# A change to a kernel

A Trainium2 kernel in raw Bass. Each change is traced through the code before it is run; then its result is given, and at the end why.

## The inputs

From the reference program:

~~~python
D_MODEL = 1024
BATCH = 1
SEQ = 256
DEPTH = 2
DEC_BATCH = 8
DEC_SEQ = 1
PAST_LEN = 2048
PAGE_SIZE = 128
N_MIXERS = 2
N_A = (DEPTH + 1) // 2
N_B = DEPTH // 2
GDN_HEADS = 8
GDN_DK = 128
GDN_DV = 128
CONV_W = 4
GDN_CHUNK = 64
GDN_CONV_DIM = GDN_HEADS * (2 * GDN_DK + GDN_DV)
GDN_PROJ = GDN_CONV_DIM + GDN_HEADS * GDN_DV + 2 * GDN_HEADS
ATT_HEADS = 8
KV_HEADS = 4
GROUP = ATT_HEADS // KV_HEADS
HEAD_DIM = D_MODEL // ATT_HEADS
ROT_DIM = HEAD_DIM // 4
ROPE_THETA = 500000.0
MOBA_BLOCK = 256
MOBA_TOPK = 3
Q_CHUNK = 16
ATT_PROJ = (ATT_HEADS + 2 * KV_HEADS) * HEAD_DIM
D_FF = 3584
N_EXPERTS = 8
TOP_K = 2
EPS = 1e-6
kernel_name = "hybrid_gdn_moba_decode_step"
~~~

The reference program's inputs, by name, type and shape:

~~~text
x_prompt: float32 [1, 256, 1024]
x_sample: float32 [8, 1, 1024]
state_conv: float32 [1, 8, 3, 3072]
state_delta: float32 [1, 8, 8, 128, 128]
cache_k: float32 [1, 160, 128, 4, 128]
cache_v: float32 [1, 160, 128, 4, 128]
page_table: int32 [8, 16]
norm_mix: float32 [2, 1024]
norm_ffn: float32 [2, 1024]
norm_final: float32 [1024]
gdn_w_in: float32 [1, 1024, 4112]
gdn_conv_w: float32 [1, 4, 3072]
gdn_a_log: float32 [1, 8]
gdn_dt_bias: float32 [1, 8]
gdn_o_norm: float32 [1, 128]
gdn_w_out: float32 [1, 1024, 1024]
att_w_in: float32 [1, 1024, 2048]
att_w_out: float32 [1, 1024, 1024]
ffn_w_gate: float32 [1, 1024, 3584]
ffn_w_up: float32 [1, 1024, 3584]
ffn_w_down: float32 [1, 3584, 1024]
moe_router: float32 [1, 1024, 8]
moe_w_gate: float32 [1, 8, 1024, 3584]
moe_w_up: float32 [1, 8, 1024, 3584]
moe_w_down: float32 [1, 8, 3584, 1024]
~~~

## The kernel

This version passes the check below. Parts that the changes do not touch are left out, as marked.

~~~python
from contextlib import ExitStack
import numpy as np
import concourse.bass as bass
from concourse import mybir
F32 = mybir.dt.float32
I32 = mybir.dt.int32
ALU = mybir.AluOpType
ACT = mybir.ActivationFunctionType
AX = mybir.AxisListType.X
P = 128
D = 1024
KT = D // P
NPR = 256
NS = 8
T = NPR + NS
TOK_TILES = ((0, P), (P, P), (NPR, NS))
H = 8
KVH = 4
DK = 128
CONV_W = 4
QKV = 3 * H
CH = 2
NI = CH * H
GRP = 4
NG = NI // GRP
LEVELS = 7
FT = 3584 // P
NE = 8
N_PAGES = 16
PAGE = 128
PPC = 8
BLOCKS = N_PAGES * PAGE // 256
TOPK = 3
ROT = 32
POS0 = N_PAGES * PAGE
SCALE = DK ** -0.5
EPS = 1e-6
BIG = 1e30
SLOTS = 8
SLOT = 4096
C_IN = 0
C_STATE = C_IN + 8
C_OUT = C_STATE + 2
C_GU = C_OUT + 2
C_DOWN = C_GU + FT // 2
C_AIN = C_DOWN + KT
C_K = C_AIN + 4
C_V = C_K + 2 * NS
C_AOUT = C_V + 2 * NS
C_MOE = C_AOUT + 2
MOE_CHUNKS = FT // 2 + KT
STORES = 6
assert C_MOE % SLOTS == 0
def fills_per_chunk(n):
    return 16 * (PPC if C_K <= n < C_AOUT else 1)
def full_value(n):
    return sum(fills_per_chunk(m) for m in range(n % SLOTS, n + 1, SLOTS))
def moe_fills(slot):
    return 16 * len(range(slot, MOE_CHUNKS, SLOTS))
CST = {}
_at = 0
for _name, _n in (("ident", P), ("ones", P), ("upper", P), ("causal", P), ("before", 64), ("eps", 2)):
    CST[_name] = (_at, _n)
    _at += _n
CST_N = _at
PRM = {}
_at = 0
for _name, _n in (("gain", 5 * KT), ("o_gain", 1), ("conv_w", QKV * CONV_W), ("a_log", H), ("dt_bias", H),
# ... lines 69 to 71 left out
PRM_N = _at
ROPE_N = ROT + 2 * T
def program(nc, x_in, cst_in, lmask_in, rope_in, prm_in, conv_in, table_in, gdn_in_w, state_in, gdn_out_w,
            ffn_gu, ffn_down, att_in_w, k_pages, v_pages, att_out_w, moe_gu, moe_down,
            y_out, convp_out, convs_out, deltap_out, deltas_out, kv_out):
    with ExitStack() as ctx:
        def sb(name, shape, dt=F32):
            return ctx.enter_context(nc.sbuf_tensor(name, shape, dt))
        def sem(name):
            return ctx.enter_context(nc.semaphore(name))
        ring = sb("ring", [P, SLOTS, SLOT])
        xT = sb("xT", [P, KT, T])
        hT = sb("hT", [P, KT, T])
        scr = sb("scr", [P, 48 * T])
        cst = sb("cst", [P, CST_N])
        prm = sb("prm", [P, PRM_N])
        conv_prev = sb("conv_prev", [P, QKV, CONV_W - 1, NS])
        raw = sb("raw", [P, 2, CONV_W - 1 + T])
        conv_last = sb("conv_last", [P, QKV, CONV_W - 1])
        conv_new = sb("conv_new", [P, QKV, NS])
        small = sb("small", [P, 768])
        table = sb("table", [1, NS * N_PAGES], I32)
        bank = [ctx.enter_context(nc.psum_tensor(f"bank{i}", [P, 512], F32))[:, :] for i in range(8)]
        def c_(name):
            a, n = CST[name]
            return cst[:, a:a + n]
        def p_(name):
            a, n = PRM[name]
            return prm[:, a:a + n]
        ident, ones, upper, causal = c_("ident"), c_("ones"), c_("upper"), c_("causal")
        before = c_("before").rearrange("p (i j) -> p i j", i=8)
        eps, eps_q = cst[:, CST["eps"][0]:CST["eps"][0] + 1], cst[:, CST["eps"][0] + 1:CST["eps"][0] + 2]
# ... lines 104 to 107 left out
        rms = raw[:, 0, CONV_W - 1:]
        def carve(base, at, *dims):
            n = int(np.prod(dims))
            v = base[:, at:at + n]
            if len(dims) == 2:
                v = v.rearrange("p (a b) -> p a b", b=dims[1])
            if len(dims) == 3:
                v = v.rearrange("p (a b c) -> p a b c", b=dims[1], c=dims[2])
            return v
# ... lines 117 to 121 left out
        core = ring[:, 4:8, :].rearrange("p s n -> p (s n)")
# ... lines 123 to 126 left out
        X = carve(core, 8192, NI, P)
        Z = carve(core, 10240, NI, P)
        Y = carve(core, 12288, NI, P)
# ... lines 130 to 138 left out
        sm_at = [0]
        def sm(*dims):
            v = carve(small, sm_at[0], *dims)
            sm_at[0] += int(np.prod(dims))
            return v
# ... lines 144 to 162 left out
        gate_b = carve(scr, FT * T, NE, T)
# ... lines 164 to 167 left out
        at = 16 * T + ROPE_N
# ... lines 169 to 193 left out
        den = carve(hflat, 1816, NS, H)
        bias_wide = scr[0:8, at - 1536:at - 512].rearrange("p (b n) -> p b n", b=8)
        r_at = FT * T + NE * T
        gate_d = carve(scr, r_at, NE, T)
        weighted = carve(scr, r_at + NE * T, 2, T)
        rl = sm(3, NE)
        rcmp = carve(scr, 0, 3 * NE, NE)
        req = carve(scr, 192, 3 * NE, NE)
        rrank = carve(scr, 384, 3, NE)
        rmax = carve(scr, 408, 3)
        rgate = carve(scr, 416, 3, NE)
        gT = scr[0:8, 448:448 + T]
        ring_full = [sem(f"ring_full{s}") for s in range(SLOTS)]
        x_loaded, prm_loaded, lmask_loaded, rope_loaded = sem("x_loaded"), sem("prm_loaded"), sem("lmask_loaded"), sem("rope_loaded")
        table_loaded = sem("table_loaded")
        stored = sem("stored")
        states_stored = sem("states_stored")
# ... lines 211 to 228 left out
            sem("sou"), sem("sout_ps"), sem("snew"))
        osq_done, osum, oroot, o_normed = sem("osq_done"), sem("osum"), sem("oroot"), sem("o_normed")
        outp, out_added = sem("outp"), sem("out_added")
        f_gate, f_up, f_silu, f_act, f_down, f_added = (sem(f"f_{n}") for n in ("gate", "up", "silu", "act", "down", "added"))
        m_gate, m_up, m_silu, m_act, m_down, m_added = (sem(f"m_{n}") for n in ("gate", "up", "silu", "act", "down", "added"))
        x_sum = sem("x_sum")
        aproj, aproj_sb, rot_ps, roped, v_ps, v_sb = sem("aproj"), sem("aproj_sb"), sem("rot_ps"), sem("roped"), sem("v_ps"), sem("v_sb")
        sc_ps, sc_max, sc_exp, p_sb, pT_ps, pT_sb, po_ps, po_sb = (
            sem("sc_ps"), sem("sc_max"), sem("sc_exp"), sem("p_sb"), sem("pT_ps"), sem("pT_sb"), sem("po_ps"), sem("po_sb"))
        k_read, l_sb, l_turned, st_red, st_turned, prod_done, lnew_ps, bias_done = (
            sem("k_read"), sem("l_sb"), sem("l_turned"), sem("st_red"), sem("st_turned"), sem("prod_done"), sem("lnew_ps"), sem("bias_done"))
        pn_arg, pn_exp, pnd_done, bias_ps, parg, pexp, den_ps, v_read, od_done = (
            sem("pn_arg"), sem("pn_exp"), sem("pnd_done"), sem("bias_ps"), sem("parg"), sem("pexp"), sem("den_ps"), sem("v_read"), sem("od_done"))
        aout, aout_added = sem("aout"), sem("aout_added")
        r_ps, r_arg, r_exp, r_gate, r_turned, r_diag, gb_ps, gb_sb = (
            sem("r_ps"), sem("r_arg"), sem("r_exp"), sem("r_gate"), sem("r_turned"), sem("r_diag"), sem("gb_ps"), sem("gb_sb"))
        mm = nc.tensor.matmul
        def tile4(n):
            return ring[:, n % SLOTS, :].rearrange("p (c k m) -> p c k m", c=4, k=KT)
        block = ctx.enter_context(nc.Block())
        @block.sync
        def _(sp):
# ... lines 251 to 272 left out
            def load(n, src, size=SLOT):
                slot_free(n)
                if 4 <= n - C_STATE < 8:
                    sp.wait_ge(core_done, 1)
                sp.dma_start(ring[:, n % SLOTS, 0:size], src).then_inc(ring_full[n % SLOTS], 16)
            for n in range(8):
                load(C_IN + n, gdn_in_w[n])
# ... lines 280 to 336 left out
        def _(pe):
            def arrived(n):
                pe.wait_ge(ring_full[n % SLOTS], full_value(n))
            def norm_sums(i):
                pe.wait_ge(squares, i + 1)
                for k in range(KT):
                    last = mm(bank[7][:, 0:T], ones, hT[:, k, :], start=(k == 0), stop=(k == KT - 1))
                last.then_inc(sum_sq, 1)
# ... lines 345 to 378 left out
            def turn(g, src):
                n = 2 * g + src
                if n >= 2:
                    pe.wait_ge(turned_sb, n - 1)
                for j in range(GRP):
                    i = GRP * g + j
                    c, h = i // H, i % H
                    last = nc.tensor.transpose(bank[6 + n % 2][:, P * j:P * (j + 1)],
                                               qkv[:, H * (1 + src) + h, P * c:P * (c + 1)], ident)
                last.then_inc(turned, 1)
# ... lines 389 to 517 left out
            def out_projection(first, src, src_ready, done, added):
                for d in range(KT):
                    if d % 4 == 0:
                        arrived(first + d // 4)
                    if d >= 4:
                        pe.wait_ge(added, d - 3)
                    for h in range(H):
                        if d == 0:
                            src_ready(h)
                        last = mm(bank[4 + d % 4][:, 0:T], tile4(first + d // 4)[:, d % 4, h, :], src[:, h, :],
                                  start=(h == 0), stop=(h == H - 1))
                    last.then_inc(done, 1)
            def o_ready(h):
                pe.wait_ge(o_normed, h + 1)
                if h == 0:
                    pe.wait_ge(o_sb, 4)
                    pe.wait_ge(s_sb, 4)
            out_projection(C_OUT, oT, o_ready, outp, out_added)
            def feed_forward(e, slot_of, wait_full, gate_s, up_s, act_s, down_s, added_s):
                for f in range(FT):
                    if f % 2 == 0:
                        wait_full(f // 2)
                    w = ring[:, slot_of(f // 2), :].rearrange("p (f u k m) -> p f u k m", f=2, u=2, k=KT)
                    pe.wait_ge(act_s, e * FT + f - 1) if not isinstance(e, int) or e * FT + f >= 2 else None
                    for u, s in ((0, gate_s), (1, up_s)):
                        for k in range(KT):
                            last = mm(bank[2 * (f % 2) + u][:, 0:T], w[:, f % 2, u, k, :], hT[:, k, :],
                                      start=(k == 0), stop=(k == KT - 1))
                        last.then_inc(s, 1)
                for d in range(KT):
                    wait_full(FT // 2 + d)
                    w = ring[:, slot_of(FT // 2 + d), 0:FT * P].rearrange("p (f m) -> p f m", m=P)
                    if not isinstance(e, int) or e * KT + d >= 3:
                        pe.wait_ge(added_s, e * KT + d - 2)
                    for f in range(FT):
                        if d == 0:
                            pe.wait_ge(act_s, e * FT + f + 1)
                        last = mm(bank[4 + d % 3][:, 0:T], w[:, f, :], aT[:, f, :], start=(f == 0), stop=(f == FT - 1))
                    last.then_inc(down_s, 1)
# ... lines 557 to 561 left out
            def rotate(c):
                pe.wait_ge(rope_loaded, 16)
                pe.wait_ge(aproj_sb, c + 1)
                if c >= 2:
                    pe.wait_ge(roped, c - 1)
                mm(bank[4 + c % 2][0:ROT, 0:T], rot_p, aq[:, c, :], start=True, stop=True).then_inc(rot_ps, 1)
# ... lines 568 to 586 left out
            def scores(h):
                if h >= 2:
                    pe.wait_ge(sc_max, h - 1)
                kv = 8 + h // 2
                mm(bank[h % 2][:, 0:P], aq[:, h, 0:P], aq[:, kv, 0:P], start=True, stop=True)
                mm(bank[h % 2][:, P:3 * P], aq[:, h, P:2 * P], aq[:, kv, 0:2 * P],
                   start=True, stop=True).then_inc(sc_ps, 1)
            def turn_probs(h):
                pe.wait_ge(p_sb, h + 1)
                if h >= 2:
                    pe.wait_ge(pT_sb, h - 1)
                for j in range(3):
                    last = nc.tensor.transpose(bank[2 + h % 2][:, P * j:P * (j + 1)], pr_s[:, h % 2, P * j:P * (j + 1)], ident)
                last.then_inc(pT_ps, 1)
            def values(h):
                pe.wait_ge(pT_sb, h + 1)
                pe.wait_ge(v_sb, 2)
                if h >= 2:
                    pe.wait_ge(po_sb, h - 1)
                b, kv = bank[4 + h % 2], h // 2
                mm(b[:, 0:P], v_tok[:, kv, :], pr_T[:, h % 2, 0:P], start=True, stop=True)
                mm(b[:, P:2 * P], v_tok[:, kv, :], pr_T[:, h % 2, P:2 * P], start=True, stop=False)
                mm(b[:, P:2 * P], v_tok[:, KVH + kv, :], pr_T[:, h % 2, 2 * P:3 * P],
                   start=False, stop=True).then_inc(po_ps, 1)
# ... lines 611 to 638 left out
            nc.tensor.transpose(bank[2][0:NS, 0:P], st_max, ident)
            nc.tensor.transpose(bank[2][0:NS, P:2 * P], st_sum, ident).then_inc(st_turned, 1)
            pe.wait_ge(bias_done, 1)
            pe.wait_ge(po_sb, H)
# ... lines 643 to 665 left out
            def att_ready(h):
                if h == 0:
                    pe.wait_ge(po_sb, H)
                    pe.wait_ge(od_done, 1)
# ... lines 670 to 673 left out
                for k in range(KT):
                    last = mm(bank[0][0:n, NE * i:NE * i + NE], hT[:, k, t0:t0 + n], router[:, k, :],
                              start=(k == 0), stop=(k == KT - 1))
            last.then_inc(r_ps, 1)
            pe.wait_ge(r_gate, 1)
            for i, (t0, n) in enumerate(TOK_TILES):
                last = nc.tensor.transpose(bank[1][0:NE, t0:t0 + n], rgate[0:n, i, :], ident[0:n, 0:n])
            last.then_inc(r_turned, 1)
            pe.wait_ge(r_diag, 1)
            for e in range(NE):
                if e >= 2:
                    pe.wait_ge(gb_sb, e - 1)
                mm(bank[2 + e % 2][:, 0:T], ones[0:NE, :], gate_d[0:NE, e, :], start=True, stop=True).then_inc(gb_ps, 1)
            pe.wait_ge(gb_sb, NE)
            def expert(e):
                def full(i):
                    s = i % SLOTS
                    pe.wait_ge(ring_full[s], e * moe_fills(s) + (full_value(C_MOE + s) + 16 * (i // SLOTS)))
                feed_forward(e, lambda i: i % SLOTS, full, m_gate, m_up, m_act, m_down, m_added)
            expert(0)
            with pe.Fori(1, NE) as e:
                expert(e)
            norm_sums(4)
        @block.scalar
        def _(act):
            steps = [0]
            def link(ins):
                steps[0] += 1
                ins.then_inc(act_link, 1)
                act.wait_ge(act_link, steps[0])
            A = nc.scalar.activation
            act.dma_start(xT[:, :, :], x_in).then_inc(x_loaded, 16)
            act.dma_start(cst[:, :], cst_in).then_inc(prm_loaded, 16)
            act.dma_start(prm[:, :], prm_in).then_inc(prm_loaded, 16)
# ... lines 708 to 710 left out
            def norm_root(i):
                act.wait_ge(sum_sq, i + 1)
                A(rms, bank[7][:, 0:T], ACT.Sqrt, bias=eps, scale=1.0 / D).then_inc(root, 1)
            act.wait_ge(consts_set, 1)
            norm_root(0)
            act.wait_ge(normed, KT)
            for c in range(QKV + 1):
                if c < QKV:
                    act.wait_ge(proj, c + 1)
                    if c >= 2:
                        act.wait_ge(conv_done, c - 1)
                        act.wait_ge(raw_saved, c - 1)
                    A(raw[:, c % 2, CONV_W - 1:], bank[c % 4][:, 0:T], ACT.Copy).then_inc(raw_ready, 1)
                if c >= 1:
                    act.wait_ge(conv_done, c)
                    A(qkv[:, c - 1, 0:NPR], qkv[:, c - 1, 0:NPR], ACT.Silu).then_inc(silu_done, 1)
            act.wait_ge(conv_s_done, 1)
            A(qkv[:, :, NPR:T], qkv[:, :, NPR:T], ACT.Silu).then_inc(silu_done, 1)
            for h in range(H):
                act.wait_ge(proj, QKV + h + 1)
                A(zT[:, h, :], bank[h % 4][:, 0:T], ACT.Silu).then_inc(z_ready, 1)
            for c in range(2 * H):
                act.wait_ge(qk_sum, c + 1)
                if c < H:
                    A(nrm[:, c, :], bank[c % 4][:, 0:T], ACT.Sqrt, bias=eps_q, scale=float(DK)).then_inc(qk_root, 1)
                else:
                    A(nrm[:, c, :], bank[c % 4][:, 0:T], ACT.Sqrt, bias=eps, scale=1.0).then_inc(qk_root, 1)
            act.wait_ge(gates_a, 1)
            A(beta, ba[:, :, 0:H], ACT.Exp, scale=-1.0)
            A(e_alog, p_("a_log"), ACT.Exp)
            link(A(t_exp, t_abs, ACT.Exp, scale=-1.0))
            A(t_exp, t_exp, ACT.Ln, bias=ones[:, 0:1]).then_inc(gates_e, 1)
            act.wait_ge(cum_sb, 1)
            A(neg_ecum, cum, ACT.Exp)
            A(e_end, e_end, ACT.Exp)
            A(ge_s[0:NS], gdec[0:NS, 2, :], ACT.Exp)
            A(to_end, to_end, ACT.Exp).then_inc(cum_exp, 1)
            def untuck(g):
                for src, dst in ((0, ktok), (1, vtok)):
                    n = 2 * g + src
                    act.wait_ge(turned, n + 1)
                    A(dst[:, GRP * g:GRP * (g + 1), :].rearrange("p i n -> p (i n)"), bank[6 + n % 2][:, :],
                      ACT.Copy).then_inc(turned_sb, 1)
            for g in range(NG):
                act.wait_ge(arg_done, g + 1)
                if g >= CH:
                    A(Y[:, GRP * (g - 2):GRP * (g - 1), :].rearrange("p i n -> p (i n)"), bank[0][:, :],
                      ACT.Exp).then_inc(ecum_row, 1)
                A(decT[:, g % 2, :], decT[:, g % 2, :], ACT.Exp).then_inc(dec_exp, 1)
                untuck(g)
            for c in range(CH):
                for g in range(2):
# ... lines 763 to 765 left out
                    A(oT[:, GRP * g:GRP * (g + 1), P * c:P * (c + 1)],
                      bank[6 + g][:, :].rearrange("p (h t) -> p h t", t=P), ACT.Copy).then_inc(o_sb, 1)
            for h in range(H):
                act.wait_ge(osum, h + 1)
                A(osq[:, h, :], bank[2 + h % 2][:, 0:T], ACT.Sqrt, bias=eps, scale=1.0 / DK).then_inc(oroot, 1)
            norm_root(1)
            def silus(e, gate_s, act_s, silu_s):
                for f in range(FT):
                    act.wait_ge(gate_s, e * FT + f + 1)
                    if not isinstance(e, int) or e * FT + f >= 2:
                        act.wait_ge(act_s, e * FT + f - 1)
                    A(sil[:, f % 2, :], bank[2 * (f % 2)][:, 0:T], ACT.Silu).then_inc(silu_s, 1)
            silus(0, f_gate, f_act, f_silu)
            norm_root(2)
            for c in range(16):
                act.wait_ge(aproj, c + 1)
                if c == 0:
                    act.dma_start(rope, rope_in).then_inc(rope_loaded, 16)
                A(aq[:, c, :], bank[c % 4][:, 0:T], ACT.Copy).then_inc(aproj_sb, 1)
            for t in range(CH):
                act.wait_ge(v_ps, t + 1)
                A(v_tok[:, KVH * t:KVH * (t + 1), :].rearrange("p i n -> p (i n)"), bank[6 + t][:, :],
                  ACT.Copy).then_inc(v_sb, 1)
            def p_exp(h):
                act.wait_ge(sc_max, h + 1)
                i, m = h % 2, 2 * (h % 2)
                A(pr_s[:, i, 0:P], pr_s[:, i, 0:P], ACT.Exp, bias=pmax[:, m:m + 1], accum_out=psums[:, m:m + 1])
                A(pr_s[:, i, P:3 * P], pr_s[:, i, P:3 * P], ACT.Exp, bias=pmax[:, m + 1:m + 2],
                  accum_out=psums[:, m + 1:m + 2]).then_inc(sc_exp, 1)
            def p_turned(h):
                act.wait_ge(pT_ps, h + 1)
                if h >= 2:
                    act.wait_ge(po_ps, h - 1)
                A(pr_T[:, h % 2, :], bank[2 + h % 2][:, 0:3 * P], ACT.Copy).then_inc(pT_sb, 1)
            def p_out(h):
                act.wait_ge(po_ps, h + 1)
                A(o_att[:, h, 0:NPR], bank[4 + h % 2][:, 0:NPR], ACT.Copy).then_inc(po_sb, 1)
            for i in range(H + 2):
                if i < H:
# ... lines 805 to 809 left out
            for i in range(2):
                act.wait_ge(k_read, NS * (i + 1))
                A(logit[:, 4 * i:4 * i + 4, :].rearrange("p b n -> p (b n)"), bank[6 + i][:, :], ACT.Copy).then_inc(l_sb, 1)
            act.wait_ge(pn_arg, 1)
            A(pn8, pn8, ACT.Exp).then_inc(pn_exp, 1)
            for i in range(2):
                act.wait_ge(parg, i + 1)
                A(prob[:, 4 * i:4 * i + 4, :], prob[:, 4 * i:4 * i + 4, :], ACT.Exp).then_inc(pexp, 1)
            norm_root(3)
            act.wait_ge(r_arg, 1)
            A(rgate, rgate, ACT.Exp).then_inc(r_exp, 1)
            for e in range(NE):
                act.wait_ge(gb_ps, e + 1)
                A(gate_b[:, e, :], bank[2 + e % 2][:, 0:T], ACT.Copy).then_inc(gb_sb, 1)
            silus(0, m_gate, m_act, m_silu)
            with act.Fori(1, NE) as e:
                silus(e, m_gate, m_act, m_silu)
            norm_root(4)
        @block.gpsimd
        def _(pool):
            steps = [0]
            def link(ins):
                steps[0] += 1
                ins.then_inc(pool_link, 1)
                pool.wait_ge(pool_link, steps[0])
            G = nc.gpsimd
            link(G.memset(raw[:, :, :], 0.0))
            link(G.memset(small[:, :], 0.0))
            G.memset(small[:, 766:767], 0.0).then_inc(consts_set, 1)
            for c in range(QKV):
                pool.wait_ge(raw_ready, c + 1)
                G.tensor_copy(conv_last[:, c, :], raw[:, c % 2, NPR:NPR + CONV_W - 1])
                G.tensor_copy(conv_new[:, c, :], raw[:, c % 2, NPR + CONV_W - 1:]).then_inc(raw_saved, 1)
            pool.wait_ge(raw_saved, QKV)
            pool.wait_ge(prm_loaded, 48)
            dst = qkv[:, :, NPR:T]
            tmp = nrm[:, 0, 0:QKV * NS].rearrange("p (c b) -> p c b", b=NS)
            wide_w = lambda j: conv_w[:, :, j:j + 1].to_broadcast([P, QKV, NS])
            link(G.tensor_tensor(dst, conv_prev[:, :, 0, :], wide_w(0), ALU.mult))
            for j in range(1, CONV_W):
                src = conv_prev[:, :, j, :] if j < CONV_W - 1 else conv_new[:, :, :]
                link(G.tensor_tensor(tmp, src, wide_w(j), ALU.mult))
                if j < CONV_W - 1:
                    link(G.tensor_tensor(dst, dst, tmp, ALU.add))
                else:
                    G.tensor_tensor(dst, dst, tmp, ALU.add).then_inc(conv_s_done, 1)
            pool.dma_start(convp_out, conv_last[:, :, :]).then_inc(stored, 16)
            pool.dma_start(convs_out[:, :, 0:CONV_W - 2, :], conv_prev[:, :, 1:, :]).then_inc(stored, 16)
            pool.dma_start(convs_out[:, :, CONV_W - 2, :], conv_new[:, :, :]).then_inc(stored, 16)
            pool.wait_ge(sread_ps, 1)
            pool.wait_ge(su_done, 1)
            for i in range(8):
                s = states[:, 8 * i:8 * i + 8, :]
                G.tensor_tensor(s, s, row_b[:, 1, 8 * i:8 * i + 8].unsqueeze(2).to_broadcast([P, 8, DK]),
                                ALU.mult).then_inc(sdecayed, 1)
            pool.wait_ge(st_sb, 1)
            for i in range(16):
                if i >= 2:
                    pool.wait_ge(sout_ps, i - 1)
                G.tensor_tensor(wide[:, i % 2, :].rearrange("p (a v) -> p a v", a=4),
                                kv_rows[:, 0, :].unsqueeze(1).to_broadcast([64, 4, DK]),
                                ident[0:64, 4 * i:4 * i + 4].unsqueeze(2).to_broadcast([64, 4, DK]),
                                ALU.mult).then_inc(st_sb, 1)
            pool.wait_ge(snew, 16)
            pool.dma_start(deltas_out, states[:, :, :]).then_inc(states_stored, 16)
            pool.wait_ge(s_sb, 4)
            pool.wait_ge(o_sb, 4)
            pool.dma_start(deltap_out, S_fin).then_inc(stored, 16)
            pool.wait_ge(stored, 64)
            pool.wait_ge(states_stored, 16)
            G.memset(small[:, 766:767], 0.0).then_inc(core_done, 1)
            pool.wait_ge(roped, 12)
            pool.wait_ge(aproj_sb, 16)
            pool.dma_start(kv_out, aq[:, 8:16, :]).then_inc(stored, 16)
            pool.wait_ge(normed, 5 * KT)
            pool.dma_start(y_out, hT[:, :, :]).then_inc(stored, 16)
        @block.vector
        def _(dve):
            steps = [0]
            def link(ins):
                steps[0] += 1
                ins.then_inc(dve_link, 1)
                dve.wait_ge(dve_link, steps[0])
            V = nc.vector
            def norm(i):
                V.tensor_tensor(hT[:, :, :], xT[:, :, :], xT[:, :, :], ALU.mult).then_inc(squares, 1)
                dve.wait_ge(root, i + 1)
                link(V.reciprocal(rms, rms))
                for k in range(KT):
                    V.scalar_tensor_tensor(out=hT[:, k, :], in0=xT[:, k, :], scalar=gain[:, i, k:k + 1], in1=rms,
                                           op0=ALU.mult, op1=ALU.mult).then_inc(normed, 1)
# ... lines 901 to 1064 left out
            def add_out(done, added):
                for d in range(KT):
                    dve.wait_ge(done, d + 1)
                    V.tensor_tensor(xT[:, d, :], xT[:, d, :], bank[4 + d % 4][:, 0:T], ALU.add).then_inc(added, 1)
                dve.wait_ge(added, KT)
            add_out(outp, out_added)
            norm(1)
            def gated(e, up_s, silu_s, act_s):
                for f in range(FT):
                    dve.wait_ge(silu_s, e * FT + f + 1)
                    dve.wait_ge(up_s, e * FT + f + 1)
                    V.tensor_tensor(aT[:, f, :], sil[:, f % 2, :], bank[2 * (f % 2) + 1][:, 0:T], ALU.mult)\
                        .then_inc(act_s, 1)
# ... lines 1078 to 1106 left out
            def p_scale(h):
                i, m = h % 2, 2 * (h % 2)
                dve.wait_ge(sc_exp, h + 1)
                link(V.reciprocal(prec[:, m:m + 2], psums[:, m:m + 2]))
                V.tensor_scalar(pr_s[:, i, 0:P], pr_s[:, i, 0:P], prec[:, m:m + 1], None, ALU.mult)
                V.tensor_scalar(pr_s[:, i, P:3 * P], pr_s[:, i, P:3 * P], prec[:, m + 1:m + 2], None, ALU.mult)\
                    .then_inc(p_sb, 1)
# ... lines 1114 to 1151 left out
            V.tensor_tensor(bias_wide, bias8.unsqueeze(1).to_broadcast([8, 8, P]),
                            ident[0:8, 0:8].unsqueeze(2).to_broadcast([8, 8, P]), ALU.mult).then_inc(bias_done, 1)
            V.scalar_tensor_tensor(out=pn8, in0=lnew, scalar=SCALE, in1=m8, op0=ALU.mult, op1=ALU.add).then_inc(pn_arg, 1)
            dve.wait_ge(pn_exp, 1)
            V.tensor_tensor(pnd[0:8], pn8.unsqueeze(2).to_broadcast([8, 8, 8]),
                            ident[0:8, 0:8].unsqueeze(1).to_broadcast([8, 8, 8]), ALU.mult).then_inc(pnd_done, 1)
            dve.wait_ge(bias_ps, 2)
            dve.wait_ge(l_sb, 2)
            for i in range(2):
                V.scalar_tensor_tensor(out=prob[:, 4 * i:4 * i + 4, :].rearrange("p b n -> p (b n)"),
                                       in0=logit[:, 4 * i:4 * i + 4, :].rearrange("p b n -> p (b n)"), scalar=SCALE,
                                       in1=bank[4 + i][:, :], op0=ALU.mult, op1=ALU.add).then_inc(parg, 1)
            link(V.tensor_copy(pnb.rearrange("p h b -> p (h b)"), bank[2][:, 256:320]))
            for i in range(2):
# ... lines 1166 to 1185 left out
            link(V.tensor_tensor(r4(req), other, own, ALU.is_equal))
            link(V.tensor_tensor(r4(req), r4(req), before.unsqueeze(1).to_broadcast([P, 3, NE, NE]), ALU.mult))
            link(V.tensor_tensor(rcmp, rcmp, req, ALU.add))
            link(V.tensor_reduce(rrank.rearrange("p t e -> p (t e)"), rcmp, AX, ALU.add))
            V.tensor_scalar(rrank, rrank, 1.5, None, ALU.is_lt)
            link(V.tensor_reduce(rmax, rl, AX, ALU.max))
            V.tensor_tensor(rgate, rl, rmax.unsqueeze(2).to_broadcast([P, 3, NE]), ALU.subtract).then_inc(r_arg, 1)
            dve.wait_ge(r_exp, 1)
            link(V.tensor_tensor(rgate, rgate, rrank, ALU.mult))
            link(V.tensor_reduce(rmax, rgate, AX, ALU.add))
            link(V.reciprocal(rmax, rmax))
            V.tensor_tensor(rgate, rgate, rmax.unsqueeze(2).to_broadcast([P, 3, NE]), ALU.mult).then_inc(r_gate, 1)
            dve.wait_ge(r_turned, 1)
            link(V.tensor_copy(gT, bank[1][0:NE, 0:T]))
            V.tensor_tensor(gate_d[0:NE], gT.unsqueeze(1).to_broadcast([NE, NE, T]),
                            ident[0:NE, 0:NE].unsqueeze(2).to_broadcast([NE, NE, T]), ALU.mult).then_inc(r_diag, 1)
            dve.wait_ge(gb_sb, NE)
            dve.wait_ge(stored, 16 * 5)
            def expert(e):
                gated(e, m_up, m_silu, m_act)
                for d in range(KT):
                    dve.wait_ge(m_down, e * KT + d + 1)
                    g = gate_b[:, e, :] if isinstance(e, int) else gate_b[:, bass.ds(e, 1), :].rearrange("p a t -> p (a t)")
                    V.tensor_tensor(weighted[:, d % 2, :], bank[4 + d % 3][:, 0:T], g, ALU.mult).then_inc(m_added, 1)
                    dve.wait_ge(m_added, e * KT + d + 1)
                    last = V.tensor_tensor(xT[:, d, :], xT[:, d, :], weighted[:, d % 2, :], ALU.add)
                last.then_inc(x_sum, 1)
                dve.wait_ge(x_sum, e + 1)
            expert(0)
            with dve.Fori(1, NE) as e:
                expert(e)
            norm(4)
def _constants():
    r = np.arange(P)
    c = {
        "ident": np.eye(P), "ones": np.ones((P, P)), "upper": r[:, None] <= r[None, :],
        "causal": np.where(r[None, :] <= r[:, None], 0.0, -BIG),
        "before": np.tile((np.arange(8)[None, :] < np.arange(8)[:, None]).reshape(1, 64), (P, 1)),
        "eps": np.tile(np.array([[EPS, EPS * DK]]), (P, 1)),
    }
    cst = np.concatenate([np.asarray(c[n], np.float32) for n in CST], axis=1)
    masks = []
    for level in range(LEVELS):
        s = 1 << level
        same = (r[:, None] // (2 * s)) == (r[None, :] // (2 * s))
        masks.append(same & ((r[:, None] // s) % 2 == 1) & ((r[None, :] // s) % 2 == 0))
    lmask = np.stack(masks, axis=1).reshape(P, LEVELS * P).astype(np.float32)
    half = ROT // 2
    rot = np.zeros((P, ROT), np.float32)
    rot[np.arange(half) + half, np.arange(half)] = -1.0
    rot[np.arange(half), np.arange(half) + half] = 1.0
    inv = np.power(np.float32(500000.0), -np.arange(half, dtype=np.float32) * np.float32(2.0 / ROT))
    pos = np.concatenate([np.arange(NPR), np.full(NS, POS0)]).astype(np.float32)
    ang = np.tile((pos[None, :] * inv[:, None]).astype(np.float32), (2, 1))
    rope = np.zeros((P, ROPE_N), np.float32)
    rope[:, :ROT] = rot
    rope[:ROT, ROT:ROT + T] = np.cos(ang)
    rope[:ROT, ROT + T:] = np.sin(ang)
    return cst, lmask, rope
def kernel(**inputs):
# ... lines 1246 to 1251 left out
    def columns(w, per_chunk):
        k, n = w.shape
        t = w.reshape(k // P, P, n // (P * per_chunk), per_chunk, P).transpose(2, 1, 3, 0, 4)
        return cont(t.reshape(t.shape[0], P, -1))
    def gate_up(g, u):
        e = g.shape[0]
        parts = [w.reshape(e, KT, P, FT // 2, 2, P).transpose(0, 3, 2, 4, 1, 5) for w in (g, u)]
        return cont(_np.stack(parts, axis=4)).reshape(e * (FT // 2), P, SLOT)
    def down(w):
        e = w.shape[0]
        return cont(w.reshape(e, FT, P, KT, P).transpose(0, 3, 2, 1, 4)).reshape(e * KT, P, FT * P)
# ... lines 1263 to 1267 left out
    prm = {
        "gain": gains.reshape(5, KT, P).transpose(2, 0, 1), "o_gain": a["gdn_o_norm"][0][:, None],
        "conv_w": a["gdn_conv_w"][0].reshape(CONV_W, QKV, P).transpose(2, 1, 0),
        "a_log": _np.tile(a["gdn_a_log"][0][None], (P, 1)), "dt_bias": _np.tile(a["gdn_dt_bias"][0][None], (P, 1)),
# ... lines 1272 to 1294 left out
    for name, v in given.items():
        arrays[f"in_{name}"] = cont(v)
        args.append(nc.dram_tensor(f"in_{name}", v.shape, _mybir.dt.from_np(v.dtype), kind="ExternalInput").ap())
    for name, shape in outs.items():
        args.append(nc.dram_tensor(f"out_{name}", shape, F32, kind="ExternalOutput").ap())
# ... lines 1300 to 1311 left out
~~~

## The check

Each version is built for the chip and then run in the instruction-level simulator with its race detector on. The run must end, and the outputs must be finite and agree with the reference within bounds. A version can fail by a data race, a semaphore race, a deadlock, NaN or inf, wrong values, a read of memory that it has not written, or a refusal by the build. The simulator fills memory that was never written with NaN and refuses most reads of bytes that still belong to an earlier tile.

## Change 1, to the kernel above

~~~diff
--- before.py
+++ after.py
@@ -49,6 +49,7 @@
 C_AOUT = C_V + 2 * NS
 C_MOE = C_AOUT + 2
 MOE_CHUNKS = FT // 2 + KT
+CAP = 96
 STORES = 6
 assert C_MOE % SLOTS == 0
 def fills_per_chunk(n):
@@ -59,7 +60,7 @@
     return 16 * len(range(slot, MOE_CHUNKS, SLOTS))
 CST = {}
 _at = 0
-for _name, _n in (("ident", P), ("ones", P), ("upper", P), ("causal", P), ("before", 64), ("eps", 2)):
+for _name, _n in (("ident", P), ("ones", P), ("upper", P), ("causal", P), ("before", 64), ("eps", 2), ("slot_no", CAP)):
     CST[_name] = (_at, _n)
     _at += _n
 CST_N = _at
@@ -91,6 +92,7 @@
         conv_new = sb("conv_new", [P, QKV, NS])
         small = sb("small", [P, 768])
         table = sb("table", [1, NS * N_PAGES], I32)
+        dense_flag = sb("dense_flag", [1, 1], I32)
         bank = [ctx.enter_context(nc.psum_tensor(f"bank{i}", [P, 512], F32))[:, :] for i in range(8)]
         def c_(name):
             a, n = CST[name]
@@ -197,11 +199,26 @@
         gate_d = carve(scr, r_at, NE, T)
         weighted = carve(scr, r_at + NE * T, 2, T)
         rl = sm(3, NE)
+        sm_at[0] = 0
+        rpos = sm(3, NE + 1)
+        rgate = sm(3, NE + 1)
+        rrank = sm(3, NE)
+        counts = sm(NE)
+        over = sm(1)
+        s_act = carve(scr, 0, FT, CAP)
+        at = FT * CAP
+        htok = carve(scr, at, 3, D); at += 3 * D
+        xe = carve(scr, at, KT, CAP); at += KT * CAP
+        pick = carve(scr, at, 3, CAP); at += 3 * CAP
+        pick_g = carve(scr, at, 3, CAP); at += 3 * CAP
+        spread = scr[0:CAP, at:at + T]; at += T
+        yeT = carve(scr, at, KT, CAP); at += KT * CAP
+        ye = scr[0:CAP, at:at + D]; at += D
+        s_sil = carve(scr, at, 2, CAP); at += 2 * CAP
+        assert at <= 48 * T
         rcmp = carve(scr, 0, 3 * NE, NE)
         req = carve(scr, 192, 3 * NE, NE)
-        rrank = carve(scr, 384, 3, NE)
         rmax = carve(scr, 408, 3)
-        rgate = carve(scr, 416, 3, NE)
         gT = scr[0:8, 448:448 + T]
         ring_full = [sem(f"ring_full{s}") for s in range(SLOTS)]
         x_loaded, prm_loaded, lmask_loaded, rope_loaded = sem("x_loaded"), sem("prm_loaded"), sem("lmask_loaded"), sem("rope_loaded")
@@ -232,6 +249,10 @@
         f_gate, f_up, f_silu, f_act, f_down, f_added = (sem(f"f_{n}") for n in ("gate", "up", "silu", "act", "down", "added"))
         m_gate, m_up, m_silu, m_act, m_down, m_added = (sem(f"m_{n}") for n in ("gate", "up", "silu", "act", "down", "added"))
         x_sum = sem("x_sum")
+        pos_ps, over_set, h_turned, h_tok = sem("pos_ps"), sem("over_set"), sem("h_turned"), sem("h_tok")
+        picked, gathered, xe_sb, yT_sb, y_turned, ye_sb, spread_ps, spread_sb, comb, comb_added = (
+            sem("picked"), sem("gathered"), sem("xe_sb"), sem("yT_sb"), sem("y_turned"), sem("ye_sb"), sem("spread_ps"),
+            sem("spread_sb"), sem("comb"), sem("comb_added"))
         aproj, aproj_sb, rot_ps, roped, v_ps, v_sb = sem("aproj"), sem("aproj_sb"), sem("rot_ps"), sem("roped"), sem("v_ps"), sem("v_sb")
         sc_ps, sc_max, sc_exp, p_sb, pT_ps, pT_sb, po_ps, po_sb = (
             sem("sc_ps"), sem("sc_max"), sem("sc_exp"), sem("p_sb"), sem("pT_ps"), sem("pT_sb"), sem("po_ps"), sem("po_sb"))
@@ -677,22 +698,114 @@
             last.then_inc(r_ps, 1)
             pe.wait_ge(r_gate, 1)
             for i, (t0, n) in enumerate(TOK_TILES):
-                last = nc.tensor.transpose(bank[1][0:NE, t0:t0 + n], rgate[0:n, i, :], ident[0:n, 0:n])
-            last.then_inc(r_turned, 1)
-            pe.wait_ge(r_diag, 1)
-            for e in range(NE):
-                if e >= 2:
-                    pe.wait_ge(gb_sb, e - 1)
-                mm(bank[2 + e % 2][:, 0:T], ones[0:NE, :], gate_d[0:NE, e, :], start=True, stop=True).then_inc(gb_ps, 1)
-            pe.wait_ge(gb_sb, NE)
-            def expert(e):
+                out = bank[0][0:n, 32 + NE * i:32 + NE * (i + 1)]
+                for j in range(i):
+                    mm(out, ones[:, 0:n], rrank[:, j, :], start=(j == 0), stop=False)
+                mm(out, upper[0:n, 0:n], rrank[0:n, i, :], start=(i == 0), stop=True)
+            for i, (t0, n) in enumerate(TOK_TILES):
+                last = mm(bank[0][0:1, 64:64 + NE], ones[0:n, 0:1], rrank[0:n, i, :], start=(i == 0), stop=(i == 2))
+            last.then_inc(pos_ps, 1)
+            for i, (t0, n) in enumerate(TOK_TILES):
+                for half in range(2):
+                    m = 2 * i + half
+                    if m >= 2:
+                        pe.wait_ge(h_tok, m - 1)
+                    for j in range(4):
+                        last = nc.tensor.transpose(bank[2 + half][0:n, P * j:P * (j + 1)],
+                                                   hT[:, 4 * half + j, t0:t0 + n], ident)
+                    last.then_inc(h_turned, 1)
+            pe.wait_ge(h_tok, 6)
+            def expert_full(e):
                 def full(i):
-                    s = i % SLOTS
-                    pe.wait_ge(ring_full[s], e * moe_fills(s) + (full_value(C_MOE + s) + 16 * (i // SLOTS)))
-                feed_forward(e, lambda i: i % SLOTS, full, m_gate, m_up, m_act, m_down, m_added)
-            expert(0)
-            with pe.Fori(1, NE) as e:
-                expert(e)
+                    sl = i % SLOTS
+                    pe.wait_ge(ring_full[sl], e * moe_fills(sl) + (full_value(C_MOE + sl) + 16 * (i // SLOTS)))
+                return full
+            def gather(e):
+                pe.wait_ge(picked, e + 1)
+                for half in range(2):
+                    for j in range(4):
+                        k = 4 * half + j
+                        for i, (t0, n) in enumerate(TOK_TILES):
+                            last = mm(bank[6 + half][:, CAP * j:CAP * (j + 1)], htok[0:n, i, P * k:P * (k + 1)],
+                                      pick[0:n, i, :], start=(i == 0), stop=(i == 2))
+                    last.then_inc(gathered, 1)
+            def turn_y(e):
+                pe.wait_ge(yT_sb, e * KT + KT)
+                pe.wait_ge(xe_sb, 2 * e + 4)
+                for half in range(2):
+                    for j in range(4):
+                        last = nc.tensor.transpose(bank[6 + half][0:CAP, P * j:P * (j + 1)], yeT[:, 4 * half + j, :], ident)
+                    last.then_inc(y_turned, 1)
+            def combine(e, d):
+                if d == 0:
+                    pe.wait_ge(ye_sb, 2 * e + 2)
+                if d >= 2:
+                    pe.wait_ge(comb_added, e * KT + d - 1)
+                mm(bank[6 + d % 2][:, 0:T], ye[:, P * d:P * (d + 1)], spread, start=True, stop=True).then_inc(comb, 1)
+            def sparse_expert(e, first):
+                full = expert_full(e)
+                for f in range(FT):
+                    if not first:
+                        if f == 4:
+                            turn_y(e - 1)
+                        if 8 <= f < 8 + KT:
+                            combine(e - 1, f - 8)
+                    if f == 18:
+                        if not first:
+                            pe.wait_ge(comb_added, e * KT)
+                        for i, (t0, n) in enumerate(TOK_TILES):
+                            last = nc.tensor.transpose(bank[6][0:CAP, t0:t0 + n], pick_g[0:n, i, :], ident[0:n, 0:n])
+                        last.then_inc(spread_ps, 1)
+                    if f % 2 == 0:
+                        full(f // 2)
+                    if f == 0:
+                        pe.wait_ge(xe_sb, 2 * e + 2)
+                    w = ring[:, (f // 2) % SLOTS, :].rearrange("p (f u k m) -> p f u k m", f=2, u=2, k=KT)
+                    if not first or f >= 2:
+                        pe.wait_ge(m_act, e * FT + f - 1)
+                    for u, sm_ in ((0, m_gate), (1, m_up)):
+                        for k in range(KT):
+                            last = mm(bank[2 * (f % 2) + u][:, 0:CAP], w[:, f % 2, u, k, :], xe[:, k, :],
+                                      start=(k == 0), stop=(k == KT - 1))
+                        last.then_inc(sm_, 1)
+                for d in range(KT):
+                    if d == 2:
+                        pe.wait_ge(spread_sb, e + 1)
+                        gather(e + 1)
+                    full(FT // 2 + d)
+                    w = ring[:, (FT // 2 + d) % SLOTS, 0:FT * P].rearrange("p (f m) -> p f m", m=P)
+                    if not first or d >= 2:
+                        pe.wait_ge(yT_sb, e * KT + d - 1)
+                    for f in range(FT):
+                        if d == 0:
+                            pe.wait_ge(m_act, e * FT + f + 1)
+                        last = mm(bank[4 + d % 2][:, 0:CAP], w[:, f, :], s_act[:, f, :], start=(f == 0), stop=(f == FT - 1))
+                    last.then_inc(m_down, 1)
+            def dense_expert(e):
+                feed_forward(e, lambda i: i % SLOTS, expert_full(e), m_gate, m_up, m_act, m_down, m_added)
+            pe.wait_ge(over_set, 1)
+            dense = pe.value_load(dense_flag[0:1, 0:1], min_val=0, max_val=1)
+            with pe.If(dense == 0):
+                gather(0)
+                sparse_expert(0, True)
+                with pe.Fori(1, NE) as e:
+                    sparse_expert(e, False)
+                turn_y(NE - 1)
+                for d in range(KT):
+                    combine(NE - 1, d)
+            with pe.Else():
+                for i, (t0, n) in enumerate(TOK_TILES):
+                    last = nc.tensor.transpose(bank[1][0:NE, t0:t0 + n], rgate[0:n, i, 0:NE], ident[0:n, 0:n])
+                last.then_inc(r_turned, 1)
+                pe.wait_ge(r_diag, 2)
+                for e in range(NE):
+                    if e >= 2:
+                        pe.wait_ge(gb_sb, e - 1)
+                    mm(bank[2 + e % 2][:, 0:T], ones[0:NE, :], gate_d[0:NE, e, :], start=True, stop=True).then_inc(gb_ps, 1)
+                pe.wait_ge(gb_sb, NE)
+                dense_expert(0)
+                with pe.Fori(1, NE) as e:
+                    dense_expert(e)
             norm_sums(4)
         @block.scalar
         def _(act):
@@ -817,13 +930,64 @@
                 A(prob[:, 4 * i:4 * i + 4, :], prob[:, 4 * i:4 * i + 4, :], ACT.Exp).then_inc(pexp, 1)
             norm_root(3)
             act.wait_ge(r_arg, 1)
-            A(rgate, rgate, ACT.Exp).then_inc(r_exp, 1)
-            for e in range(NE):
-                act.wait_ge(gb_ps, e + 1)
-                A(gate_b[:, e, :], bank[2 + e % 2][:, 0:T], ACT.Copy).then_inc(gb_sb, 1)
-            silus(0, m_gate, m_act, m_silu)
-            with act.Fori(1, NE) as e:
-                silus(e, m_gate, m_act, m_silu)
+            A(rgate[:, :, 0:NE], rgate[:, :, 0:NE], ACT.Exp).then_inc(r_exp, 1)
+            act.wait_ge(stored, 16 * 5)
+            for i, (t0, n) in enumerate(TOK_TILES):
+                for half in range(2):
+                    m = 2 * i + half
+                    act.wait_ge(h_turned, m + 1)
+                    A(htok[0:n, i, 512 * half:512 * (half + 1)], bank[2 + half][0:n, :], ACT.Copy).then_inc(h_tok, 1)
+            def take_gathered(e):
+                for half in range(2):
+                    act.wait_ge(gathered, 2 * e + half + 1)
+                    A(xe[:, 4 * half:4 * half + 4, :].rearrange("p k n -> p (k n)"), bank[6 + half][:, 0:4 * CAP],
+                      ACT.Copy).then_inc(xe_sb, 1)
+            def take_turned(e):
+                for half in range(2):
+                    act.wait_ge(y_turned, 2 * e + half + 1)
+                    if not isinstance(e, int) or e > 0:
+                        act.wait_ge(comb, e * KT)
+                    A(ye[:, 512 * half:512 * (half + 1)], bank[6 + half][0:CAP, :], ACT.Copy).then_inc(ye_sb, 1)
+            def sparse_expert(e, first):
+                for f in range(FT):
+                    if f == 4 and not first:
+                        if isinstance(e, int):
+                            take_turned(e - 1)
+                        else:
+                            for half in range(2):
+                                act.wait_ge(y_turned, 2 * e + half - 1)
+                                A(ye[:, 512 * half:512 * (half + 1)], bank[6 + half][0:CAP, :], ACT.Copy).then_inc(ye_sb, 1)
+                    if f == 18:
+                        act.wait_ge(spread_ps, e + 1)
+                        if not first:
+                            act.wait_ge(comb, e * KT)
+                        A(spread, bank[6][0:CAP, 0:T], ACT.Copy).then_inc(spread_sb, 1)
+                    act.wait_ge(m_gate, e * FT + f + 1)
+                    if not first or f >= 2:
+                        act.wait_ge(m_act, e * FT + f - 1)
+                    A(s_sil[:, f % 2, :], bank[2 * (f % 2)][:, 0:CAP], ACT.Silu).then_inc(m_silu, 1)
+                for d in range(KT):
+                    if d == 2:
+                        take_gathered(e + 1)
+                    act.wait_ge(m_down, e * KT + d + 1)
+                    if not first and d == 0:
+                        act.wait_ge(y_turned, 2 * e)
+                    A(yeT[:, d, :], bank[4 + d % 2][:, 0:CAP], ACT.Copy).then_inc(yT_sb, 1)
+            act.wait_ge(over_set, 1)
+            dense = act.value_load(dense_flag[0:1, 0:1], min_val=0, max_val=1)
+            with act.If(dense == 0):
+                take_gathered(0)
+                sparse_expert(0, True)
+                with act.Fori(1, NE) as e:
+                    sparse_expert(e, False)
+                take_turned(NE - 1)
+            with act.Else():
+                for e in range(NE):
+                    act.wait_ge(gb_ps, e + 1)
+                    A(gate_b[:, e, :], bank[2 + e % 2][:, 0:T], ACT.Copy).then_inc(gb_sb, 1)
+                silus(0, m_gate, m_act, m_silu)
+                with act.Fori(1, NE) as e:
+                    silus(e, m_gate, m_act, m_silu)
             norm_root(4)
         @block.gpsimd
         def _(pool):
@@ -1189,19 +1353,51 @@
             link(V.tensor_reduce(rrank.rearrange("p t e -> p (t e)"), rcmp, AX, ALU.add))
             V.tensor_scalar(rrank, rrank, 1.5, None, ALU.is_lt)
             link(V.tensor_reduce(rmax, rl, AX, ALU.max))
-            V.tensor_tensor(rgate, rl, rmax.unsqueeze(2).to_broadcast([P, 3, NE]), ALU.subtract).then_inc(r_arg, 1)
+            V.tensor_tensor(rgate[:, :, 0:NE], rl, rmax.unsqueeze(2).to_broadcast([P, 3, NE]), ALU.subtract).then_inc(r_arg, 1)
             dve.wait_ge(r_exp, 1)
-            link(V.tensor_tensor(rgate, rgate, rrank, ALU.mult))
-            link(V.tensor_reduce(rmax, rgate, AX, ALU.add))
+            rg = rgate[:, :, 0:NE]
+            link(V.tensor_tensor(rg, rg, rrank, ALU.mult))
+            link(V.tensor_reduce(rmax, rg, AX, ALU.add))
             link(V.reciprocal(rmax, rmax))
-            V.tensor_tensor(rgate, rgate, rmax.unsqueeze(2).to_broadcast([P, 3, NE]), ALU.mult).then_inc(r_gate, 1)
-            dve.wait_ge(r_turned, 1)
-            link(V.tensor_copy(gT, bank[1][0:NE, 0:T]))
-            V.tensor_tensor(gate_d[0:NE], gT.unsqueeze(1).to_broadcast([NE, NE, T]),
-                            ident[0:NE, 0:NE].unsqueeze(2).to_broadcast([NE, NE, T]), ALU.mult).then_inc(r_diag, 1)
-            dve.wait_ge(gb_sb, NE)
+            V.tensor_tensor(rg, rg, rmax.unsqueeze(2).to_broadcast([P, 3, NE]), ALU.mult).then_inc(r_gate, 1)
+            dve.wait_ge(pos_ps, 1)
+            link(V.memset(rpos, -1.0))
+            V.tensor_tensor(rpos[:, 0:2, 0:NE], bank[0][:, 32:32 + 2 * NE].rearrange("p (i e) -> p i e", i=2), rrank[:, 0:2, :],
+                            ALU.mult)
+            V.tensor_tensor(rpos[0:NS, 2, 0:NE], bank[0][0:NS, 32 + 2 * NE:32 + 3 * NE], rrank[0:NS, 2, :], ALU.mult)
+            link(V.tensor_copy(counts[0:1, :], bank[0][0:1, 64:64 + NE]))
+            V.tensor_scalar(rpos[:, :, 0:NE], rpos[:, :, 0:NE], -1.0, None, ALU.add)
+            link(V.tensor_reduce(over[0:1, :], counts[0:1, :], AX, ALU.max))
+            V.tensor_scalar(dense_flag[:, :], over[0:1, :], CAP + 0.5, None, ALU.is_gt).then_inc(over_set, 1)
+            dve.wait_ge(over_set, 1)
             dve.wait_ge(stored, 16 * 5)
-            def expert(e):
+            def pick_tokens(e):
+                for i, (t0, n) in enumerate(TOK_TILES):
+                    at_e = e if isinstance(e, slice) else bass.ds(e, 1)
+                    V.tensor_scalar(pick_g[0:n, i, :], c_("slot_no")[0:n], rpos[0:n, i, at_e], rgate[0:n, i, at_e],
+                                    ALU.is_equal, ALU.mult)
+                    last = V.tensor_scalar(pick[0:n, i, :], c_("slot_no")[0:n], rpos[0:n, i, at_e], None, ALU.is_equal)
+                last.then_inc(picked, 1)
+            def add_combined(e, d):
+                dve.wait_ge(comb, e * KT + d + 1)
+                V.tensor_tensor(xT[:, d, :], xT[:, d, :], bank[6 + d % 2][:, 0:T], ALU.add).then_inc(comb_added, 1)
+            def sparse_expert(e, first):
+                for f in range(FT):
+                    if not first and 8 <= f < 8 + KT:
+                        dve.wait_ge(comb, e * KT + (f - 8 + 1 - KT))
+                        if f == 8:
+                            dve.wait_ge(comb_added, (e - 1) * KT)
+                        V.tensor_tensor(xT[:, f - 8, :], xT[:, f - 8, :], bank[6 + f % 2][:, 0:T], ALU.add)\
+                            .then_inc(comb_added, 1)
+                    if f == 22:
+                        dve.wait_ge(spread_ps, e + 1)
+                        dve.wait_ge(gathered, 2 * e + 2)
+                        pick_tokens(e + 1)
+                    dve.wait_ge(m_silu, e * FT + f + 1)
+                    dve.wait_ge(m_up, e * FT + f + 1)
+                    V.tensor_tensor(s_act[:, f, :], s_sil[:, f % 2, :], bank[2 * (f % 2) + 1][:, 0:CAP], ALU.mult)\
+                        .then_inc(m_act, 1)
+            def dense_expert(e):
                 gated(e, m_up, m_silu, m_act)
                 for d in range(KT):
                     dve.wait_ge(m_down, e * KT + d + 1)
@@ -1211,9 +1407,25 @@
                     last = V.tensor_tensor(xT[:, d, :], xT[:, d, :], weighted[:, d % 2, :], ALU.add)
                 last.then_inc(x_sum, 1)
                 dve.wait_ge(x_sum, e + 1)
-            expert(0)
-            with dve.Fori(1, NE) as e:
-                expert(e)
+            dense = dve.value_load(dense_flag[0:1, 0:1], min_val=0, max_val=1)
+            with dve.If(dense == 0):
+                pick_tokens(0)
+                sparse_expert(0, True)
+                with dve.Fori(1, NE) as e:
+                    sparse_expert(e, False)
+                for d in range(KT):
+                    add_combined(NE - 1, d)
+                dve.wait_ge(comb_added, NE * KT)
+            with dve.Else():
+                dve.wait_ge(r_turned, 1)
+                V.tensor_copy(gT, bank[1][0:NE, 0:T]).then_inc(r_diag, 1)
+                dve.wait_ge(r_diag, 1)
+                V.tensor_tensor(gate_d[0:NE], gT.unsqueeze(1).to_broadcast([NE, NE, T]),
+                                ident[0:NE, 0:NE].unsqueeze(2).to_broadcast([NE, NE, T]), ALU.mult).then_inc(r_diag, 1)
+                dve.wait_ge(gb_sb, NE)
+                dense_expert(0)
+                with dve.Fori(1, NE) as e:
+                    dense_expert(e)
             norm(4)
 def _constants():
     r = np.arange(P)
@@ -1221,7 +1433,7 @@
         "ident": np.eye(P), "ones": np.ones((P, P)), "upper": r[:, None] <= r[None, :],
         "causal": np.where(r[None, :] <= r[:, None], 0.0, -BIG),
         "before": np.tile((np.arange(8)[None, :] < np.arange(8)[:, None]).reshape(1, 64), (P, 1)),
-        "eps": np.tile(np.array([[EPS, EPS * DK]]), (P, 1)),
+        "eps": np.tile(np.array([[EPS, EPS * DK]]), (P, 1)), "slot_no": np.tile(np.arange(CAP)[None], (P, 1)),
     }
     cst = np.concatenate([np.asarray(c[n], np.float32) for n in CST], axis=1)
     masks = []
~~~

### Trace

1. Hunks in order.
   - `CAP = 96`; `cst` gains 96 columns as `slot_no`; new `dense_flag` [1,1] I32.
   - `sm_at[0] = 0` restarts `small` for `rpos`, `rgate`, `rrank`, `counts`, `over`. New `scr` views run from `s_act` to `s_sil`.
   - 14 new semaphores.
   - PE: position counts in bank 0, `hT` turned through banks 2/3, gather, turn, spread and combine in banks 6/7, down products in banks 4/5, and If/Else on `dense`.
   - ACT: `htok`, `xe`, `ye`, `spread`, `s_sil`, `yeT`.
   - DVE: positions, flag, `pick_tokens`, gated product, adds into `xT`, Else path.
   - Host: `slot_no` values 0..95.

2. Space. Growth is 384 + 4 bytes. Known sizes: ring 131072, `xT` and `hT` 16896, `scr` 50688, `cst` 674*4 = 2696, `conv_prev` 2304, `raw` 2136, `conv_last` 288, `conv_new` 768, `small` 3072, `table` 512, flag 4, together 210436. The Trainium skill gives about 208 KiB usable, leaving about 2,400 bytes for `prm`. Its printed entries are 40+1+96+8+8 = 153 floats = 612 bytes. The rest of `prm` is in omitted lines; a router of 64 floats and a 16-column gate weight of 128 floats would give 1380 in all. The total cannot be formed exactly, so a little risk stays.

3. `scr` views: `s_act` 0..2688, `htok` ..5760, `xe` ..6528, `pick` ..6816, `pick_g` ..7104, `spread` ..7368, `yeT` ..8136, `ye` ..9160, `s_sil` ..9352, below 12672. Does ACT overwrite `aq` while `kv_out` still reads it? ACT has `act.wait_ge(stored, 16 * 5)`: four earlier stores plus `kv_out` make 80, and `y_out` comes later. DVE has the same wait before `pick_tokens`.

4. `small` views: `rpos` 0..27, `rgate` ..54, `rrank` ..78, `counts` ..86, `over` 86. Does `rl` overlap? It was carved after all earlier views; their sizes are omitted, though the gate values go before it. `rgate` column 8 is never freshly written, but Pool zeroes `small` first and later data there is old. It is read only by `pick_tokens(8)` into `pick_g`, which no spread then reads.

5. Positions. Tile 1 sums `ones` with `rrank[:,0]` plus `upper` with tile 1; tile 2 uses M=8. Columns are 32..56 and counts 64..72. Each group ends before the next starts, so a start that clears bank bits harms no open sum. The logits at 0..24 were read before `r_gate`. A selected token gets its inclusive count minus 1, others -1. For tile 2, partitions above 7 stay -1 and become -2, and column 8 becomes no slot, since the -1 memset stays.
   The memset is linked. The two `rpos` products precede `link(V.tensor_copy(counts...))`, whose completion is awaited before the in-place subtract. Its result is followed by a linked reduce and `over_set`. A count of 96 gives slots 0..95; 97 exceeds 96.5 and selects dense.

6. Turning `hT`: m=0,1 fill banks 2,3; m=2 waits `h_tok` 1; m=5 waits 4. PE then waits 6. The reuse is covered.

7. Entering expert 0. `picked` 1 permits `gather(0)`, 384 columns in banks 6 and 7. `norm_root(3)` read bank 7 before `hT` was normed. ACT takes them and `xe_sb` reaches 2, which PE awaits at f=0. Banks 0..3 for f=0,1: `over_set` follows the DVE reads of bank 0, and `h_tok` 6 covers 2 and 3. At f=18 the spread goes in bank 6, free through `xe_sb` 2.

8. Does DVE replace `pick` early? At f=22 it waits `spread_ps` e+1 and `gathered` 2e+2; both readers are finished. `gather(e+1)` at d=2 waits `spread_sb` e+1 and `picked` e+2. ACT processes down d=0,1 before `take_gathered(e+1)`, and `m_down` for d=1 means PE has finished all gate and up reads of `xe`. PE down d=2 follows the gather and needs `yT_sb` e*8+1, already given. No cycle.

9. Middle expert e=3. PE f=4: `turn_y(2)` waits `yT_sb` 24 and `xe_sb` 8; gathers 0..3 give 8. ACT waits `y_turned` 2*3+half-1 = 5, 6 and reaches `ye_sb` 6. Is `ye` still read by `combine(1,...)`? The loop form omits the comb wait, but ACT waited `comb` 16 at f=18 of expert 2, so that closes. `combine(2,0)` waits `ye_sb` 6. DVE at f=8 waits `comb` 24+(1-8)=17 and reads bank 6; at f=15 it waits 24 and reads bank 7. PE d=2 waits `comb_added` 17. At f=18 PE waits `comb_added` 24, freeing both banks, and ACT waits `comb` 24 before replacing `spread`.

10. Other rotations. Gate banks: f=0 of e=3 waits `m_act` 83, the product of f=26. Down: d=0 waits `yT_sb` 23, the d=6 copy in bank 4; d=1 waits 24. `yeT[:,0]` is replaced after `y_turned` 6. `s_sil` slots wait `m_act` likewise. DVE writes `s_act` only after PE's new up product, which follows the previous down products in PE order.

11. Last expert. `pick_tokens(8)` reads index 8 of 9, in bounds, and gives an all-zero `pick`; `gather(8)` makes `gathered` 18 and `xe_sb` 18. `turn_y(7)` waits `yT_sb` 64 and `xe_sb` 18. `take_turned(7)` waits `y_turned` 15, 16 and `comb` 56. `combine(7,0)` waits `ye_sb` 16. DVE adds to `comb_added` 64 and waits it. Norm 4 reuses bank 7 after `squares` 5, which follows those reads.

12. Does the ring supply still advance? `m_gate`, `m_up` grow by 28 and `m_down` by 8 per expert as before; `m_added` and `x_sum` stop in the sparse branch. `slot_free` and `load_expert` are partly left out, so which count they use cannot be read.

13. Operands. `combine` has K=96, output [128,264], one bank. `pick_tokens` uses [n,1] scalars at a register offset in SBUF, same dtype. No GpSimd PSUM operand is added. All three engines load `dense_flag` after `over_set`, and nobody rewrites it. The Else path orders `gT` by `r_diag` 1 and PE by 2; `gate_b` is copied before use, and `h_tok` 6 precedes `r_turned`.

14. Arithmetic: a one-hot gather, an expert on at most 96 slots with empty slots zero, and a gate-weighted spread added into `xT` reproduce the dense sum. The riskiest access is ACT's rewrite of `ye` inside the loop, closed by `act.wait_ge(comb, e * KT)` at f=18 of the preceding expert. Residual doubt lies in space and the hidden ring waits. The forecast is a pass.

Verdict before the run: it passes the check (chance of passing: 80 in 100).

### Result

The version passed the check.

## Why change 1 passed

A near version failed with a data race:

~~~text
RaceCondition: Single-core race (core 0)
WRITE(scr) without proper synchronization with prior op READ(scr) that updates stored to 80, but this WRITE only waited on stored >= 64. The prior op is SDMA packets on SWDGE queue 0 (qPoolDynamic) engines 0,1,2,3,4,5,6,7,8,9,10,11,12,13,14,15 (#5 on engine 0).
Prior Instruction I-9669 :  PL DMACopy wait:S[aproj_sb]>=16 out=[dt.float32@out_kv_set:[[2112, 128], [1, 2112]]] in=[dt.float32@scr_set+2112:[[12672, 128], [1, 2112]]] queue=qPoolDynamic mode=Copy oob_is_err=True cce_op=AluOpType.bypass single_packet=False ant_dge_precooked=False  update:S[stored]+=16
[cut]
~~~

From that version to this one:

~~~diff
--- before.py
+++ after.py
@@ -932,4 +932,5 @@
             act.wait_ge(r_arg, 1)
             A(rgate[:, :, 0:NE], rgate[:, :, 0:NE], ACT.Exp).then_inc(r_exp, 1)
+            act.wait_ge(stored, 16 * 5)
             for i, (t0, n) in enumerate(TOK_TILES):
                 for half in range(2):
~~~

The place most likely to break is the first ACT write into reused `scr`. `pool.dma_start(kv_out, aq[:, 8:16, :])` reads floats 2112 to 4224 of each partition. `htok` starts at `FT * CAP` = 2688 and runs to 5760, so its tile 0 (2688 to 3712) lies inside that read.

`act.wait_ge(stored, 16 * 5)` stands before the first `htok` copy. Four earlier stores on `stored` give 64 and `kv_out` gives 80; `y_out` is issued only after the last norm, so 80 does mean that `kv_out` has finished.

The near version lacks that one line. Its message names the I-9669 read at `scr_set+2112`, length 2112, and a WRITE(scr) ordered only after `stored >= 64`. The write's instruction is cut off; likely it is the ACT `htok` copy. The 64 likely reaches ACT from Pool's `pool.wait_ge(stored, 64)` through `core_done`.

DVE's own `dve.wait_ge(stored, 16 * 5)` comes before `pick_tokens`, but ACT's `htok` copies do not wait for it. In the old kernel that DVE wait stood before the expert's writes to `aT`, and `htok` did not exist.

The rule comes from the message and the code. It agrees with the Trainium skill's DMA page: only the full semaphore increment says that a DMA is done.

On a chip. No chip run of this version is shown, and a pass in the simulator leaves that open.

The trace in hindsight. The forecast was right. Step 3 decided it: it set `htok` against `aq` and closed the pair with `act.wait_ge(stored, 16 * 5)`, counting to 80. Step 14 called the `ye` rewrite the riskiest access; the near run points to `htok` instead. Step 2's `prm` size, step 4's position of `rl` and step 12's ring waits rested on left-out lines. The pass settles that the build found space and that the path taken had no reported race or deadlock. Which branch `dense` selected is not printed, so the other branch is not run.

To carry over. When a change gives an engine a new early write into reused scratch, compare its range with every DMA still reading that scratch, and find a wait for the DMA's full count that orders this engine's write; a later wait on another engine does not.
